# A change to a kernel

A Trainium2 kernel in raw Bass. Each change is traced through the code before it is run; then its result is given, and at the end why.

## The inputs

From the reference program:

~~~python
D_MODEL = 1024
BATCH = 1
SEQ = 256
DEPTH = 2
F32 = jnp.float32
PLE_DIM = 256
EPS = 1e-6
NEG = -1e30
TINY = 1e-30
SSD_W = D_MODEL
SSD_HEAD_DIM = 64
SSD_H = SSD_W // SSD_HEAD_DIM
SSD_G = 2
SSD_HG = SSD_H // SSD_G
SSD_N = 128
SSD_CONV = 5
SSD_XBC = SSD_W + 2 * SSD_G * SSD_N
SSD_CHUNK = 64
HG_W = D_MODEL
HG_HEAD_DIM = 128
HG_H = HG_W // HG_HEAD_DIM
HG_CHUNK = 16
ML_W = D_MODEL
ML_HEAD_DIM = 128
ML_H = ML_W // ML_HEAD_DIM
ML_CHUNK = 64
N_BRANCH = 3
D_FF = 2816
FFN_CONV = 3
IN_SIZES = (SSD_W, SSD_XBC, 2 * SSD_H,
            HG_W, 2 * HG_W, HG_W, HG_W,
            ML_W, ML_W, ML_W, 2 * ML_H, 2 * ML_H, ML_W,
            N_BRANCH * D_MODEL)
N_IN = sum(IN_SIZES)
DEPTH_2 = 1
MIX_WIDTH = D_MODEL
ATTN_WIDTH = MIX_WIDTH // 2
POOL_WIDTH = MIX_WIDTH - ATTN_WIDTH
N_DIFF_HEADS = 4
DIFF_HEAD_DIM = ATTN_WIDTH // (2 * N_DIFF_HEADS)
DIFF_VALUE_DIM = 2 * DIFF_HEAD_DIM
ROT_DIM = DIFF_HEAD_DIM // 4
ROPE_THETA = 500000.0
Q_BLOCK = 128
TOP_K_IN_GROUP = 2
def setup_inputs(seed=0):
    out = dict(first_inputs(seed))
    for name, value in second_inputs(seed + 1).items():
        if name != "x":
            out[name + "_2"] = value
    return out
def setup_inputs(seed=0):
    import zlib
    import numpy as np
    out = dict(_drawn_inputs(seed))
    spreads = {}
    factors = {'ssd_d': 6.849,
     'ssd_norm_g': 3.826,
     'hg_lb_raw': 5.278,
     'hg_norm_g': 6.539,
     'ml_i_bias': 8.0,
     'ml_norm_g': 7.413,
     'norm_ffn_g': 2.998,
     'ffn_conv_b': 3.005,
     'norm1_g_2': 8.0,
     'lambda_q1_2': 8.0,
     'lambda_k1_2': 8.0,
     'lambda_q2_2': 3.501,
     'lambda_k2_2': 8.0,
     'subln_g_2': 8.0,
     'pool_scale_2': 4.29,
     'norm2_g_2': 6.824,
     'b_router_group_2': 8.0,
     'b_router_expert_2': 8.0,
     'final_g_2': 2.957}
    for name, (base, spread) in spreads.items():
        noise = np.random.default_rng([zlib.crc32(name.encode()), seed]).standard_normal(out[name].shape)
        drawn = base * np.exp(spread * noise) if base else spread * noise
        out[name] = jnp.asarray(drawn.astype(out[name].dtype))
    for name, factor in factors.items():
        out[name] = (out[name] * factor).astype(out[name].dtype)
    return out
~~~

## The kernel

This version passes the check below. Parts that the changes do not touch are left out, as marked.

~~~python
from contextlib import ExitStack
import numpy as np
import concourse.bass as bass
from concourse import mybir
F32 = mybir.dt.float32
U32 = mybir.dt.uint32
F32R = mybir.dt.float32r
I32 = mybir.dt.int32
ONE_BITS = 0x3F800000
ALU = mybir.AluOpType
ACT = mybir.ActivationFunctionType
AX_X = mybir.AxisListType.X
P = 128
D = 1024
S = 256
KC = D // P
T = S // P
DEPTH = 2
EPS = 1e-6
NEG = -1e30
TINY = 1e-30
LN_FLOOR = 2.0 ** -60
SSD_H, HG_H, ML_H = 16, 8, 8
SSD_CONV, FFN_CONV = 5, 3
FF = 2816
HG_DELAY = 1
FC = FF // P
UC = 2 * P
UNIT = KC * UC
RING = 4
ERING = 6
GBANKS = 3
KINDS = (["rows"] + ["z"] * 4 + ["xbc"] * 6 + ["hf"] * 8 + ["hq"] * 4 + ["hi"] * 4 + ["hg"] * 4
# ... lines 34 to 36 left out
OF = {k: KINDS.index(k) for k in dict.fromkeys(KINDS)}
PAIRS1 = 3
ADA1 = len(KINDS)
KINDS = KINDS + ["ada"] * (2 * PAIRS1)
UNITS = len(KINDS)
# ... lines 42 to 54 left out
ORDER = unit_order()
POS = {n: at for at, n in enumerate(ORDER)}
# ... lines 57 to 74 left out
USE, USES = bank_uses()
EARLY = [n for n, kind in enumerate(KINDS) if kind in ("z", "xbc", "hf", "hq", "hi", "hg")]
MID = [n for n, kind in enumerate(KINDS) if kind in ("gh", "gm", "bh", "bm", "out")][2:]
SPLIT = EARLY + MID + [n for n, kind in enumerate(KINDS) if kind in ("up", "down")]
SPLITS = len(SPLIT)
NTH_SPLIT = {n: i for i, n in enumerate(SPLIT)}
assert UNITS % RING == 0 and USES % GBANKS == 0
USES_PER_BANK = USES // GBANKS
PAR = {}
# ... lines 84 to 89 left out
NPAR = _at
CON = {}
# ... lines 92 to 96 left out
NCON = _at
HEADS2, HD2 = 4, 64
GROUPS, PER_GROUP = 4, 8
EXPERTS = GROUPS * PER_GROUP
LAMBDA_INIT = 0.8 - 0.6
ADA_UNITS = 6 * D // UC
PAIRS2 = ADA_UNITS // 2 - DEPTH * PAIRS1
ADA_FIRST = 6
WIN2 = ADA_FIRST
WOUT2 = WIN2 + 8 + 2 * PAIRS2 - ADA_FIRST
ROUTER = WOUT2 + 4
MOE = ROUTER + 1
UNITS2 = MOE + EXPERTS * 6
ALL_UNITS = DEPTH * UNITS + UNITS2
# ... lines 111 to 117 left out
SLOTS = 64
# ... lines 119 to 124 left out
WIN_ORDER = (6, 7, 0, 1, 2, 3, 4, 5)
def moe_order():
    out = [(0, j) for j in range(4)]
    for e in range(1, EXPERTS):
        out += [(e, j) for j in range(4)] + [(e - 1, 4), (e - 1, 5)]
    return out + [(EXPERTS - 1, 4), (EXPERTS - 1, 5)]
# ... lines 131 to 158 left out
    def put(name, a):
        c[:, CON[name]:CON[name] + a.shape[1]] = a
# ... lines 161 to 175 left out
    def __init__(self, sem, per_layer, credit=0):
        self.sem, self.per, self.credit = sem, per_layer, credit
    def at(self, lay, n):
        return lay * self.per + (self.credit + n)
class Steps:
    def __init__(self, eng, sem):
        self.eng, self.sem, self.n = eng, sem, 0
    def done(self, ins):
        ins.then_inc(self.sem, 1)
        self.n += 1
    def wait(self, back=0):
        self.eng.wait_ge(self.sem, self.n - back)
def program(nc, stream, par_d, con_d, x_d, par2_d, con2_d, out, upto=None):
    ctx = ExitStack()
    with ctx:
        def sb(name, shape, dt=F32):
            return ctx.enter_context(nc.sbuf_tensor(name, shape, dt))
        def sem(name):
            return ctx.enter_context(nc.semaphore(name))
        with nc.sbuf_tensor("ring", [P, RING, UNIT], F32) as ring, nc.sbuf_tensor("arena", [P, 130, S], F32) as arena:
            pass
        ring_r = sb("ring_r", [P, RING, UNIT], F32R)
        as_r, at = {}, 0
# ... lines 199 to 204 left out
        with nc.sbuf_tensor("u", [P, KC, S], F32) as u:
            pass
        u_r = sb("u_r", [P, KC, S], F32R)
# ... lines 208 to 225 left out
        def chunks(at, n):
            return arena[:, at:at + n, :]
        def chunks_r(at, n):
            first = max(a for a in as_r if a <= at)
            return as_r[first][:, at - first:at - first + n, :]
        def flat_r(at, n):
            return chunks_r(at, n).rearrange("p c s -> p (c s)")
        def flat(at, n):
            return arena[:, at:at + n, :].rearrange("p c s -> p (c s)")
        Z, XBC, XTOK, CB = 0, 8, 20, 28
        SE = (32, 35)
        SW = (38, 40, 16, 18)
        SPREAD, MSPREAD = (66, 68, 70, 72), (24, 26, 28, 30)
        HF, HQ, HV, HG, HK, HVT = 42, 58, 66, 74, 82, 98
        HE = (8, 16)
        HATT, HSMALL = 24, 41
        MQ, MK, MO, MERGED = 106, 114, 66, 122
        MVT, ME, MA, HSUM, GH, GM = 32, (51, 54), (82, 85), 98, 88, 8
        HID, FT, PLE, PLG = 8, (98, 100), 42, 50
        WHI, UHI, HIDHI = (58, 66, 74), 82, 102
        WHI1, ULO1 = (106, 114, 122), 90
        WHI2, UHI2, YHHI, YMHI, MGHI = (0, 42, 74), 16, (114, 116, 118, 96), 24, 114
        SQ = 106
        Q2, K2, V2, U2, V2T, O2, P2 = 0, 4, 8, 12, 16, 20, 24
        PADA, PADB, EA, WA, WAT, RD = 28, 33, (38, 42), (46, 48), (50, 52), 54
        HIDE, SG2, WB = (8, 12), 16, 20
        MEMBER, ADA = RD + 3, (60, 62)
        ADA_L = (40, 96, 16)
        UTOK, PICK, WS, PICKW, XE, SGE, HSE, HTE, YE, WNOW = 0, 8, 24, 58, 98, 106, 108, 110, 112, (56, 57)
        MORE_SLOTS = 74
        CON2_AT, PAR2_AT = 114, 121
        banks = [ctx.enter_context(nc.psum_tensor(f"bank{i}", [P, 512], F32)) for i in range(8)]
        G, A = banks[:GBANKS], banks[GBANKS:]
        E4 = G + [A[4]]
        ident = con[:, CON["ident"]:CON["ident"] + P]
        ones = con[:, CON["ones"]:CON["ones"] + P]
        mtmp = arena[0:8, XTOK:XTOK + 6, :].rearrange("p (i d) s -> p i d s", d=2)
        rtmp = arena[0:96, XTOK + 6:XTOK + 8, :]
        v2tok = flat(V2T, 4).rearrange("p (i n) -> p i n", i=T)
        xtok = flat(XTOK, 8).rearrange("p (i n) -> p i n", i=T)
        hvtok = flat(HVT, 8).rearrange("p (i n) -> p i n", i=T)
        hatt = flat(HATT, 8).rearrange("p (i a s) -> p i a s", i=T, a=4)
        mvtok = flat(MVT, 9)[:, 0:T * 8 * 129].rearrange("p (i a e) -> p i a e", i=T, a=8)
        hsum = flat(HSUM, 8).rearrange("p (i a e) -> p i a e", i=T, a=8)
        def high(n):
            return flat_r(high_at(n), KC)
        def high_at(n):
            i = NTH_SPLIT[n]
            if i < len(EARLY):
                return WHI1[i % 3]
            i -= len(EARLY)
            return WHI2[i % 3] if i < len(MID) else WHI[(i - len(MID)) % 3]
        def high_before(n):
            return [m for m in SPLIT if m < n and high_at(m) == high_at(n)][-1:]
        def halves(at, b):
            return chunks(at, 16).rearrange("p (d h) s -> p d (h s)", d=2)[:, :, 4 * b * S:4 * (b + 1) * S]
        def small_f(b):
            return flat((HE[1], MERGED)[b], KC).rearrange("p (d n) -> p d n", d=2)
        def half(x, m, which):
            return x.rearrange("p (n two m) -> p n two m", two=2, m=m)[:, :, which, :]
        def cn(name, a, b):
            return con[:, CON[name] + a:CON[name] + b]
        def pc(name, i=0):
            return par[:, PAR[name] + i:PAR[name] + i + 1]
        def c2(name, a, b):
            at = CON2[name]
            return flat(CON2_AT, 7)[:, at + a:at + b]
        def p2(name, i=0, n=1):
            at = PAR2[name]
            return flat(PAR2_AT, 3)[:, at + i:at + i + n]
        def signal(name, per_layer, credit=0):
            return Signal(sem(name), per_layer, credit)
# ... lines 298 to 301 left out
        unit_done = signal("unit_done", UNITS)
        freed = [signal(f"bank{i}_read", USES_PER_BANK) for i in range(GBANKS)]
# ... lines 304 to 307 left out
        u_ready = signal("u_ready", 16)
# ... lines 309 to 329 left out
        SPREADS = (SSD_H + ML_H) // 4
# ... lines 331 to 345 left out
        HSTEPS = 18
# ... lines 347 to 374 left out
        whi_ok = signal("weights_high_ready", SPLITS)
        wlo_ok = signal("weights_low_ready", SPLITS)
        uhi_ok = signal("u_high_ready", 24)
        ulo_ok = signal("u_low_ready", 6)
# ... lines 379 to 405 left out
        B2 = DEPTH * UNITS
        def done2(m):
            return unit_done.sem, B2 + m + 1
        def landed2(m):
            return landed[m % RING], 16 * ((B2 + m) // RING + 1)
        def e_slot(m):
            n = m % ERING
            if n < ERING - RING:
                return flat(MORE_SLOTS + 8 * n, 8)
            return ring[:, (B2 + MOE + n - (ERING - RING)) % RING, :]
        def use2(m):
            if m < WOUT2:
                k = m - WIN2
                return k % GBANKS, UB2 + 1 + k // GBANKS
            return ((2, 5), (0, 4), (1, 5), (2, 6))[m - WOUT2][0], UB2 + ((2, 5), (0, 4), (1, 5), (2, 6))[m - WOUT2][1]
        UB2 = DEPTH * USES_PER_BANK
        PAIR_BANK = ((0, UB2), (1, UB2), (2, UB2), (2, UB2 + 3), (1, UB2 + 4), (2, UB2 + 4))
        def pair2(n):
            return 2 * n if 2 * n < ADA_FIRST else 2 * n + 8
        def q_unit(j):
            return WIN2 + WIN_ORDER.index(j)
        G2 = (UB2 + 5, UB2 + 6, UB2 + 7)
        def evac(lay, unit):
            k = USE[unit]
            s = freed[k % GBANKS]
            return s.sem, s.at(lay, k // GBANKS + 1)
        def last(kind):
            return OF[kind] + KINDS.count(kind) - 1
# ... lines 434 to 531 left out
        SECOND = ("ada", "attn", "dense")
# ... lines 533 to 548 left out
        PAIRS = EXPERTS // 2
        rows_d = nc.dram_tensor("rows_scratch", (SSD_H + ML_H, 2 * S), F32, kind="Internal").ap()
# ... lines 551 to 609 left out
        def _(pe):
            RHS = {"bs": Z}
            NEED = {"bs": (ys_fin, 1)}
            HILO = {"bm": (YMHI, MO), "out": (MGHI, MERGED)}
            LATE = {OF["bm"]: 4, OF["out"]: 6}
            FIRST = {EARLY[0]: 0, MID[0]: 1, OF["bh"]: 2, OF["bm"]: 3, OF["out"]: 4, OF["up"]: 5}
# ... lines 616 to 730 left out
            def ada_products(w, m, b):
                for k in range(2):
                    for g in range(4):
                        mm = pe.matmul(G[b][32 * g:32 * g + 32, m * UC:(m + 1) * UC],
                                       mod[:, 64 + 2 * g + k:65 + 2 * g + k].broadcast_to([P, 32]), w[:, 2 * g + k, :],
                                       start=(k == 0), stop=(k == 1))
                mm.then_inc(unit_done.sem, 1)
            def ada_columns(n, b, at):
                pe.wait_ge(ada_cp, n + 1)
                for c in range(4):
                    mm = pe.matmul(G[b][:, c:c + 1], flat(at, 2)[:, c * P:(c + 1) * P], cn("quarters", 0, 1),
                                   start=True, stop=True)
                mm.then_inc(ada_mm, 1)
            def turn(src, done, lay, wait):
                for q in range(4):
                    for c in range(4):
                        mm = pe.transpose(A[q][:, c * P:(c + 1) * P],
                                          src[:, q % 2 * 4 + c, q // 2 * P:(q // 2 + 1) * P], ident)
                    mm.then_inc(done.sem, 1)
            def item(kind, k, lay):
# ... lines 751 to 838 left out
                elif kind == "hgB":
# ... lines 840 to 843 left out
                    elif k == 0:
                        pe.wait_ge(hsilu.sem, hsilu.at(lay, 1))
                        pe.wait_ge(yln.sem, yln.at(lay, 1))
                        pe.wait_ge(y_cp.sem, y_cp.at(lay, 8))
                        pe.wait_ge(*evac(lay, last("hi")))
                        pe.wait_ge(*evac(lay, last("hi") - 1))
                    e = HE[k % 2]
                    if l <= 5:
# ... lines 852 to 913 left out
                                mm = pe.transpose(A[q][:, a * S + i * P:a * S + (i + 1) * P], hsum[:, i, 2 * q + a, :], ident)
                        mm.then_inc(mhT.sem, 1)
            def norm2(n):
                for c in range(KC):
                    if c % 2 == 0:
                        pe.wait_ge(sq_ready.sem, sq_ready.at(DEPTH, 4 * (n - 1) + c // 2 + 1))
                    mm = pe.matmul(A[4][:, 0:S], ones, arena[:, SQ + c, :], start=(c == 0), stop=(c == KC - 1))
                mm.then_inc(ss_ready.sem, 1)
            def gemm2(m, x):
                b, before = use2(m)
                pe.wait_ge(*landed2(m))
                pe.wait_ge(freed[b].sem, before)
                w = ring[:, m % RING, :].rearrange("p (k m) -> p k m", k=KC)
                for c in range(2):
                    for k in range(KC):
                        if m == WIN2 and c == 0:
                            pe.wait_ge(u_ready.sem, u_ready.at(DEPTH, KC + k + 1))
                        mm = pe.matmul(G[b][:, c * S:(c + 1) * S], w[:, k, c * P:(c + 1) * P], x[:, k, :],
                                       start=(k == 0), stop=(k == KC - 1))
                mm.then_inc(unit_done.sem, 1)
            pe.wait_ge(con_in, 16)
            for lay in range(n_layers):
                for kind, k in sched:
                    item(kind, k, lay)
            if not second:
                return
            def ada_pair(n):
                b, before = PAIR_BANK[n]
                pe.wait_ge(freed[b].sem, before)
                for m in range(2):
                    pe.wait_ge(*landed2(pair2(n) + m))
                    ada_products(ring[:, (pair2(n) + m) % RING, :].rearrange("p (k m) -> p k m", k=KC), m, b)
            def ada_cols2(n):
                ada_columns(DEPTH * PAIRS1 + n, PAIR_BANK[n][0], ADA[n % 2])
            ada_pair(0)
            norm2(1)
            pe.wait_ge(lam_in, 1)
            pe.matmul(A[3][:, 0:2], con[0:64, CON["ones"]:CON["ones"] + P], small[0:64, 0:2], start=True, stop=True)\
                .then_inc(lam_mm, 1)
            ada_pair(1)
            ada_cols2(0)
            ada_pair(2)
            ada_cols2(1)
            norm2(2)
            if upto == "ada":
                return
            for m in range(WIN2, WIN2 + 8):
                gemm2(m, u)
                if m == WIN2:
                    ada_cols2(2)
                if m in (WIN2 + 5, WIN2 + 6):
                    n = m - WIN2 - 5
                    pe.wait_ge(pool_d, 1)
                    if n:
                        pe.wait_ge(pool_fin, 1)
                    for g in (2 * n, 2 * n + 1):
                        mm = pe.matmul(A[4][:, g % 2 * S:g % 2 * S + S], p2("w_pool", g * P, P), arena[:, RD + g, :],
                                       start=True, stop=True)
                    mm.then_inc(pool_mm, 1)
            ada_pair(3)
            for q in range(4):
                b, before = use2(q_unit(q))
                pe.wait_ge(freed[b].sem, before + 1)
                for c in range(2):
                    mm = pe.matmul(A[q][:, c * S:(c + 1) * S], c2("rot", 0, P), arena[:, Q2 + 2 * q + c, :],
                                   start=True, stop=True)
                mm.then_inc(rope_mm, 1)
            for q in range(2):
                b, before = use2(q_unit(4 + q))
                pe.wait_ge(freed[b].sem, before + 1)
            ada_cols2(3)
            pe.wait_ge(rope_ok, 2)
# ... lines 986 to 990 left out
            def scores(hd):
                if hd < 2:
                    pe.wait_ge(rope_ok, 4)
                    pe.wait_ge(v2T_cp, 2)
                else:
                    pe.wait_ge(sc_exp, 4 * (hd - 1))
                for i in range(T):
                    for c in range(2):
                        r = slice(64 * c, 64 * c + 64)
                        mm = pe.matmul(A[hd % 2 * 2 + c][:, i * S:(i + 1) * S], arena[r, Q2 + hd, i * P:(i + 1) * P],
                                       arena[r, K2 + hd, :], start=True, stop=True)
                mm.then_inc(sc_ok, 1)
# ... lines 1003 to 1028 left out
            def out_products(m, ks, first, last):
                b, before = use2(m)
                if first:
                    pe.wait_ge(*landed2(m))
                    pe.wait_ge(freed[b].sem, before)
                w = ring[:, m % RING, :].rearrange("p (k m) -> p k m", k=KC)
                for c in range(2):
                    for k in ks:
                        mm = pe.matmul(G[b][:, c * S:(c + 1) * S], w[:, k, c * P:(c + 1) * P], arena[:, O2 + k, :],
                                       start=(first and c == 0 and k == ks[0]), stop=(last and k == ks[-1]), skip_group_check=True)
                if last:
                    mm.then_inc(unit_done.sem, 1)
            pool, heads = range(4, KC), range(4)
            out_products(WOUT2, pool, True, False)
# ... lines 1043 to 1053 left out
            if upto == "attn":
                return
            pe.wait_ge(*landed2(ROUTER))
            w = ring[:, ROUTER % RING, :].rearrange("p (k m) -> p k m", k=KC)
            for i in range(T):
                o = A[0][:, i * 64:i * 64 + 36]
                for k in range(KC):
                    if i == 0:
                        pe.wait_ge(u_ready.sem, u_ready.at(DEPTH, 2 * KC + k + 1))
                    pe.matmul(o, u[:, k, i * P:(i + 1) * P], w[:, k, 0:36], start=(k == 0), stop=False)
                mm = pe.matmul(o, con[0:1, CON["ones"]:CON["ones"] + P], p2("b_route", 0, 36)[0:1], start=False, stop=True)
            mm.then_inc(unit_done.sem, 1)
            for q in range(4):
                for c in range(4):
# ... lines 1068 to 1100 left out
            def pick_tokens(q, n):
                if n or not isinstance(q, int) or q:
                    pe.wait_ge(x_cp, q * 2 + n)
                for c in range(4):
                    for i in range(T):
                        mm = pe.matmul(G[1][:, c * P:(c + 1) * P], utok[:, i, (4 * n + c) * P:(4 * n + c + 1) * P],
                                       pick2[:, i, q, :], start=(i == 0), stop=(i == T - 1))
                mm.then_inc(x_mm, 1)
# ... lines 1109 to 1124 left out
            def slot_turn(r, c):
                pe.wait_ge(hs_ok, r + (c + 1))
                if c or not isinstance(r, int):
                    pe.wait_ge(ht_cp, r + c)
                for k in range(4):
                    mm = pe.matmul(A[4][:, k * SLOTS:(k + 1) * SLOTS], flat(HSE, 2)[0:SLOTS, k * P:(k + 1) * P],
                                   ident[0:SLOTS, 0:SLOTS], start=True, stop=True)
                mm.then_inc(ht_mm, 1)
# ... lines 1133 to 1146 left out
            def slot_sum(r, c):
                pe.wait_ge(ye_cp, r + (c + 1))
                pe.wait_ge(wn_cp, r + (c + 1))
                start = isinstance(r, int) and c == 0
                for n in range(4):
                    for g in range(2):
                        ch = 4 * g + n
                        row = slice(64 * g, 64 * g + 64)
                        mm = pe.matmul(A[ch // 2][:, ch % 2 * S:ch % 2 * S + S], flat(YE, 2)[row, n * P:(n + 1) * P],
                                       arena[row, WNOW[c % 2], :], start=(start and n % 2 == 0), stop=False, skip_group_check=True)
                mm.then_inc(s_sum, 1)
# ... lines 1158 to 1246 left out
        def _(act):
# ... lines 1248 to 1296 left out
            def prime():
                act.activation(small[:, 255:256], eps[:, 0:1], ACT.Ln)
            def rstd_of(src, log, out, n, ready):
                st.done(act.activation(log, src, ACT.Ln, scale=1.0 / n, bias=eps[:, 0:1]))
                st.wait()
                act.activation(out, log, ACT.Exp, scale=-0.5).then_inc(ready.sem, 1)
            def ada_read(n, b, done, at):
                act.wait_ge(*done)
                act.activation(flat(at, 2), G[b][:, :], ACT.Copy).then_inc(ada_cp, 1)
            def keep_h(lay):
                act.activation(h[:].rearrange("p c s -> p (c s)"), flat(PLG, KC), ACT.Copy)
            def ada_item(k, lay):
                n = ADA1 + 2 * k + 1
                ada_read(lay * PAIRS1 + k, USE[n] % GBANKS, (unit_done.sem, unit_done.at(lay, POS[n] + 1)), ADA_L[k])
            def item(kind, k, lay):
# ... lines 1312 to 1315 left out
                elif kind == "norm":
# ... lines 1317 to 1328 left out
                    for j in range(4):
                        act.wait_ge(u_ready.sem, u_ready.at(lay, KC * k + 2 * j + 2))
                        act.activation(flat_r(UHI + 2 * j, 2), u[:, 2 * j:2 * j + 2, :].rearrange("p c s -> p (c s)"),
                                       ACT.Copy).then_inc(uhi_ok.sem, 1)
                elif kind == "square":
                    act.wait_ge(*evac(lay, OF["out"] + k))
# ... lines 1335 to 1341 left out
                elif kind == "xsplit":
# ... lines 1343 to 1348 left out
                    elif k == 4:
                        act.wait_ge(unit_done.sem, unit_done.at(lay, POS[last("bh")] + 1))
                    for j in pieces:
                        if k == 2:
# ... lines 1353 to 1357 left out
                        x = u[:, 2 * j:2 * j + 2, :].rearrange("p c s -> p (c s)") if k == 1 else flat(src + 2 * j, 2)
                        act.activation(flat_r(dst[j] if k == 2 else dst + 2 * j, 2), x, ACT.Copy).then_inc(uhi_ok.sem, 1)
                elif kind == "lb":
                    act.wait_ge(par_in, 16 * (lay + 1))
# ... lines 1362 to 1411 left out
                elif kind == "ho":
                    for n in (2 * k, 2 * k + 1):
                        act.wait_ge(ho_ok.sem, ho_ok.at(lay, n + 1))
                        act.activation(flat(HQ + 2 * n, 2), A[4][:, :], ACT.Copy).then_inc(ho_cp.sem, 1)
                elif kind == "hnorm":
                    act.wait_ge(ho_cp.sem, ho_cp.at(lay, 4))
# ... lines 1418 to 1441 left out
                elif kind in ("split", "hi"):
                    i = NTH_SPLIT[k]
                    act.wait_ge(landed[POS[k] % RING], 16 * (lay * (UNITS // RING) + POS[k] // RING + 1))
                    for m in high_before(k):
                        act.wait_ge(unit_done.sem, unit_done.at(lay, POS[m] + 1))
                    if i == len(EARLY):
                        act.wait_ge(unit_done.sem, unit_done.at(lay, POS[last("bs")] + 1))
                    elif i == len(EARLY) + 1:
                        act.wait_ge(yh_fin.sem, yh_fin.at(lay, 1))
                    elif i == len(EARLY) + 2:
                        act.wait_ge(yh_fin.sem, yh_fin.at(lay, 1))
                    elif i == len(EARLY) + len(MID):
                        act.wait_ge(unit_done.sem, unit_done.at(lay, POS[last("bh")] + 1))
                    act.activation(high(k), ring[:, POS[k] % RING, :], ACT.Copy).then_inc(whi_ok.sem, 1)
                elif kind == "hsplit":
                    act.wait_ge(hid_ok.sem, hid_ok.at(lay, k + 1))
# ... lines 1458 to 1462 left out
            def norm2(n):
                x = h[:].rearrange("p c s -> p (c s)")
                for j in range(4):
                    if n == 1:
                        act.wait_ge(h_new.sem, h_new.at(DEPTH - 1, j + 1))
                        x = flat(PLG, KC)
                    elif n == 2:
                        act.wait_ge(u_ready.sem, u_ready.at(DEPTH, 2 * j + 2))
                    elif n == 3:
                        act.wait_ge(freed[use2(WOUT2 + j)[0]].sem, use2(WOUT2 + j)[1] + 1)
                    if j == 2:
                        prime()
                    act.activation(flat(SQ + 2 * j, 2), x[:, j * 512:(j + 1) * 512], ACT.Square).then_inc(sq_ready.sem, 1)
                act.wait_ge(ss_ready.sem, ss_ready.at(DEPTH, n))
                rstd_of(A[4][:, 0:S], rstd[:, 0, 0, :], rstd[:, 1, 0, :], D, rs_ready)
            def modulate2(n):
                for c in range(KC):
                    act.wait_ge(ur_ready.sem, ur_ready.at(n - 2, c // 2 + 1))
                    scale, shift = ((48, 0), (56, 24))[n - 2]
                    act.activation(u[:, c, :], u[:, c, :], ACT.Identity, scale=mod[:, scale + c:scale + c + 1],
                                   bias=mod[:, shift + c:shift + c + 1]).then_inc(u_ready.sem, 1)
            act.dma_start(h[:].rearrange("p c s -> p (c s)"), x_d).then_inc(x_in, 16)
            act.wait_ge(eps_set, 1)
            act.wait_ge(par2_in, 16)
            act.activation(mod[:, 64:72], mod[:, 64:72], ACT.Silu).then_inc(cs_ok, 1)
            for lay in range(n_layers):
                for kind, k in sched:
                    item(kind, k, lay)
            if not second:
                return
            def ada_read2(n):
                if n >= 2:
                    act.wait_ge(ada_mm, DEPTH * PAIRS1 + n - 1)
                ada_read(DEPTH * PAIRS1 + n, PAIR_BANK[n][0], done2(pair2(n) + 1), ADA[n % 2])
            norm2(1)
            ada_read2(0)
            ada_read2(1)
            act.wait_ge(lam_mm, 1)
            act.activation(small[:, 2:4], A[3][:, 0:2], ACT.Exp).then_inc(lam_exp, 1)
            ada_read2(2)
            norm2(2)
            modulate2(2)
            if upto == "ada":
                return
            for m in range(WIN2, WIN2 + 8):
                act.wait_ge(*done2(m))
                b, before = use2(m)
                act.activation(flat(Q2 + 2 * WIN_ORDER[m - WIN2], 2), G[b][:, :], ACT.Copy).then_inc(freed[b].sem, 1)
            ada_read2(3)
            ada_read2(4)
            def exps(hd):
                act.wait_ge(sc_max, hd + 1)
                for i in range(T):
                    for c in range(2):
                        n = 4 * (hd % 2) + 2 * c + i
                        act.activation(arena[:, EA[hd % 2] + 2 * c + i, :], A[hd % 2 * 2 + c][:, i * S:(i + 1) * S], ACT.Exp,
                                       scale=HD2 ** -0.5, bias=small[:, 8 + n:9 + n],
                                       accum_out=small[:, 16 + n:17 + n]).then_inc(sc_exp, 1)
            for hd in range(HEADS2):
                if hd >= 2:
                    act.wait_ge(w2_ok, hd - 1)
                if hd == 2:
                    ada_read2(5)
# ... lines 1526 to 1547 left out
            def dense():
                act.wait_ge(*done2(MOE + 3))
                for j in range(4):
                    act.activation(arena[:, SG2 + j, :], E4[j][:, 0:S], ACT.Silu).then_inc(gate_ok, 1)
                with act.Fori(0, EXPERTS - 1) as e:
                    act.wait_ge(unit_done.sem, e * 6 + (B2 + MOE + 8))
                    for j in range(4):
                        act.wait_ge(hide_ok, e * 4 + (j + 1))
                        act.activation(arena[:, SG2 + j, :], E4[j][:, 0:S], ACT.Silu).then_inc(gate_ok, 1)
            def slots_in(q, n):
                act.wait_ge(x_mm, q * 2 + (n + 1))
                act.activation(flat(XE + 2 * n, 2), G[1][:, :], ACT.Copy).then_inc(x_cp, 1)
            def gate(r, c):
                act.wait_ge(unit_done.sem, r * 6 + (B2 + MOE + (6 * c + 2 if c or not isinstance(r, int) else 4)))
                if c or not isinstance(r, int):
                    act.wait_ge(hs_ok, r + c)
                act.activation(flat(SGE, 2)[0:SLOTS], G[0][0:SLOTS, :], ACT.Silu).then_inc(sg_ok, 1)
            def outputs(r, c):
                act.wait_ge(unit_done.sem, r * 6 + (B2 + MOE + (6 * c + 10 if c < EXPERTS - 1 else 6 * EXPERTS)))
                if c or not isinstance(r, int):
                    act.wait_ge(ye_cp, r + c)
                act.activation(flat(YE, 2), G[2][:, :], ACT.Copy).then_inc(ye_cp, 1)
            def compact():
                slots_in(0, 0)
                slots_in(0, 1)
                gate(0, 0)
                for q in range(PAIRS):
                    act.wait_ge(ws_mm, q + 1)
                    act.activation(flat(WS + 2 * q, 2), A[q % 4][:, :], ACT.Copy).then_inc(ws_cp, 1)
                gate(0, 1)
                slots_in(1, 0)
# ... lines 1579 to 1601 left out
        def _(dve):
            st = Steps(dve, dve_step)
            V = nc.vector
# ... lines 1605 to 1622 left out
            def unit(lay, n):
# ... lines 1624 to 1633 left out
                if kind == "up":
                    dve.wait_ge(center.sem, center.at(lay, 6 + j + 1))
                    taps(lay, n, FFN_CONV, "fconv_w", (j, j + FC), (FT[j % 2], FT[j % 2] + 1))
                    return
                dve.wait_ge(unit_done.sem, unit_done.at(lay, POS[n] + 1))
                bank, f = G[USE[n] % GBANKS], freed[USE[n] % GBANKS]
                if kind in ("out", "down"):
# ... lines 1641 to 1658 left out
            def decay_args(k, lay, e, spread, col, ready):
                w, row = flat(e, 3), flat(spread, 2)
                for i, d, lo, hi, at, mask in ((0, 0, 0, 256, 0, cn("mf", 0, 256)), (0, 1, 0, 128, 256, cn("mb", 128, 256)),
                                               (1, 0, 128, 256, 384, cn("mf", 0, 128)), (1, 1, 0, 256, 512, cn("mb", 0, 256))):
                    ins = stt(w[:, at:at + hi - lo], row[:, d * S + lo:d * S + hi], ntok[:, i, col(d):col(d) + 1], mask,
                              ALU.add, ALU.min)
                ins.then_inc(ready.sem, 1)
            def clamp(h):
                for c in (h, h + 8):
                    ts(arena[:, HK + c, :], arena[:, HK + c, :], lb[:, 1, c:c + 1], None, ALU.mult)
                    ins = ts(arena[:, HF + c, :], arena[:, HF + c, :], lb[:, 1, c:c + 1], lb[:, 0, c:c + 1],
                             ALU.mult, ALU.add)
                st.done(ins)
            def clamp_tails(b):
                st.wait()
                st.done(ts(small_f(b), halves(HF, b), TINY, LN_FLOOR, ALU.max, ALU.min))
                st.wait()
                ts(halves(HF, b), halves(HF, b), LN_FLOOR, None, ALU.max).then_inc(hclamp.sem, 1)
            def item(kind, k, lay):
# ... lines 1678 to 1955 left out
                elif kind in ("mlcentre", "mlscale"):
# ... lines 1957 to 1960 left out
                    if kind == "mlcentre":
# ... lines 1962 to 1965 left out
                        st.wait()
                        tt(x, x, b, ALU.subtract).then_inc(mcen.sem, 1)
                    else:
                        dve.wait_ge(msq.sem, msq.at(lay, k + 1))
# ... lines 1970 to 1983 left out
                elif kind in ("split", "lo"):
                    dve.wait_ge(whi_ok.sem, whi_ok.at(lay, NTH_SPLIT[k] + 1))
                    w = ring[:, POS[k] % RING, :]
                    tt(ring_r[:, POS[k] % RING, :], w, high(k).bitcast(F32), ALU.subtract).then_inc(wlo_ok.sem, 1)
                elif kind == "hsplit":
                    dve.wait_ge(hhi_ok.sem, hhi_ok.at(lay, k + 1))
                    x = arena[:, HID + k, :]
                    tt(flat_r(HID + k, 1), x, flat_r(HIDHI + k, 1).bitcast(F32), ALU.subtract).then_inc(hlo_ok.sem, 1)
                elif kind == "hid":
                    dve.wait_ge(silu_ok.sem, silu_ok.at(lay, k + 1))
# ... lines 1994 to 2002 left out
            def norm2(n, scale, shift):
                dve.wait_ge(rs_ready.sem, rs_ready.at(DEPTH, n))
                if shift is None:
                    for c in range(KC):
                        ins = stt(h[:, c, :] if n == 1 else arena[:, c, :], (chunks(PLG, KC) if n == 1 else h)[:, c, :], p2(scale, c),
                                  rstd[:, 1, 0, :], ALU.mult, ALU.mult)
                        if n == 1:
                            ins.then_inc(u_ready.sem, 1)
                    if n != 1:
                        ins.then_inc(y2_fin, 1)
                    return
                for j in range(4):
                    tt(u[:, 2 * j:2 * j + 2, :], h[:, 2 * j:2 * j + 2, :], rstd[:, 1, 0:1, :].broadcast_to([P, 2, S]), ALU.mult)\
                        .then_inc(ur_ready.sem, 1)
# ... lines 2017 to 2024 left out
            for k in range(PAIRS1):
                dve.wait_ge(*evac(DEPTH - 1, ADA1 + 2 * k))
            st.done(tt(mod[:, 0:24], mod[:, 0:24], p2("b_ada", 0, 24), ALU.add))
            st.wait()
# ... lines 2029 to 2031 left out
            st.done(tt(small[0:64, 0:1], lam[0:64, 0:1], lam[0:64, 1:2], ALU.mult))
            tt(small[0:64, 1:2], lam[0:64, 2:3], lam[0:64, 3:4], ALU.mult).then_inc(lam_in, 1)
            def ada_keep2(n):
                b, at = PAIR_BANK[n][0], DEPTH * PAIRS1 * 4 + 4 * n
                dve.wait_ge(ada_mm, DEPTH * PAIRS1 + n + 1)
                tt(mod[:, at:at + 4], G[b][:, 0:4], p2("b_ada", at, 4), ALU.add).then_inc(freed[b].sem, 1)
            norm2(1, "fin1_g", None)
            dve.wait_ge(lam_exp, 1)
            st.done(tt(small[:, 4:5], small[:, 3:4], small[:, 2:3], ALU.subtract))
            st.wait()
            st.done(ts(mod[:, 72:73], small[:, 4:5], -LAMBDA_INIT, None, ALU.add))
            st.wait()
            ada_keep2(0)
            ada_keep2(1)
            norm2(2, 48, 0)
            ada_keep2(2)
            if upto == "ada":
                return
            for j in (6, 7):
                b, before = use2(q_unit(j))
                dve.wait_ge(freed[b].sem, before + 1)
            W = S + 16
            pa = flat(PADA, 5)[:, 0:4 * W].rearrange("p (g w) -> p g w", g=4)
            pb = flat(PADB, 5)[:, 0:4 * W].rearrange("p (g w) -> p g w", g=4)
            st.done(V.memset(pa[:, :, 0:8], 0.0))
            st.done(V.memset(pa[:, :, W - 8:W], 0.0))
            st.done(V.tensor_copy(pa[:, :, 8:8 + S], chunks(U2, 4)))
            st.wait()
            st.done(tt(pb[:, :, 1:W], pa[:, :, 0:W - 1], pa[:, :, 1:W], ALU.add))
            st.wait()
            src, dst, lo = pb, pa, 1
            for g in range(4):
                st.done(tt(arena[:, RD + g, :], src[:, g, 8:8 + S], c2("cnt", g * S, (g + 1) * S), ALU.mult))
                st.wait()
                ins = tt(arena[:, RD + g, :], arena[:, RD + g, :], arena[:, U2 + g, :], ALU.subtract)
                if g == 3:
                    ins.then_inc(pool_d, 1)
                    break
                st.done(ins)
                k = 1 << g
                hi = W - lo if g else W
                st.done(tt(dst[:, g + 1:4, lo + k:hi - k], src[:, g + 1:4, lo:hi - 2 * k], src[:, g + 1:4, lo + 2 * k:hi], ALU.add))
                st.wait()
                src, dst, lo = dst, src, lo + k
            for n in range(2):
                dve.wait_ge(pool_mm, n + 1)
                for g in (2 * n, 2 * n + 1):
                    ins = ts(arena[:, P2 + g, :], A[4][:, g % 2 * S:g % 2 * S + S], p2("pool_s", g), None, ALU.mult)
                ins.then_inc(pool_fin, 1)
            for q in range(4):
                dve.wait_ge(rope_mm, q + 1)
                x = chunks(Q2 + 2 * q, 2)
                t = chunks(PADA + 2 * q, 2)
                sin, cos = (c2(n, 0, S).rearrange("p (c s) -> p c s", c=1).broadcast_to([P, 2, S]) for n in ("sin", "cos"))
                st.done(tt(t, A[q][:, :].rearrange("p (c s) -> p c s", c=2), sin, ALU.mult))
                st.done(tt(x, x, cos, ALU.mult))
                st.wait()
                tt(x, x, t, ALU.add).then_inc(rope_ok, 1)
            ada_keep2(3)
            for i in range(T):
                dve.wait_ge(v2T, i + 1)
                V.tensor_copy(v2tok[:, i, :], A[i][:, :]).then_inc(v2T_cp, 1)
            def maxima(hd):
                dve.wait_ge(sc_ok, hd + 1)
                if hd >= 2:
                    dve.wait_ge(w2_ok, hd - 1)
                n = 4 * (hd % 2)
                for c in range(2):
                    ins = V.tensor_reduce(small[:, 24 + n + 2 * c:26 + n + 2 * c],
                                          A[hd % 2 * 2 + c][:, :].rearrange("p (c s) -> p c s", c=2), AX_X, ALU.max)
                st.done(ins)
                st.wait()
                ts(small[:, 8 + n:12 + n], small[:, 24 + n:28 + n], -(HD2 ** -0.5), None, ALU.mult).then_inc(sc_max, 1)
            def weights(hd):
                n = 4 * (hd % 2)
                dve.wait_ge(sc_exp, 4 * (hd + 1))
# ... lines 2108 to 2122 left out
            def turned(hd):
                dve.wait_ge(w2T, hd + 1)
                if hd >= 2:
                    dve.wait_ge(o2_ok, hd - 1)
                V.tensor_copy(flat(WAT[hd % 2], 2), A[4][:, :]).then_inc(w2T_cp, 1)
# ... lines 2128 to 2137 left out
            for n in (3, 4, 5):
                dve.wait_ge(freed[PAIR_BANK[n][0]].sem, PAIR_BANK[n][1] + 1)
            st.done(stt(mod[:, 56:64], mod[:, 32:40], 1.0, p2("n2_g", 0, 8), ALU.add, ALU.mult))
            for hd in range(HEADS2):
# ... lines 2142 to 2144 left out
            for m in range(WOUT2, ROUTER):
                b, before = use2(m)
                dve.wait_ge(*done2(m))
                for c in range(2):
                    n = 2 * (m - WOUT2) + c
                    ins = stt(h[:, n, :], G[b][:, c * S:(c + 1) * S], mod[:, 16 + n:17 + n], h[:, n, :], ALU.mult, ALU.add)
                ins.then_inc(freed[b].sem, 1)
            norm2(3, 56, 24)
            if upto == "attn":
                return
            dve.wait_ge(*done2(ROUTER))
            lg = flat(RD, 1)[:, 0:T * 36].rearrange("p (i n) -> p i n", i=T)
            st.done(V.tensor_copy(lg, A[0][:, 0:128].rearrange("p (i n) -> p i n", i=T)[:, :, 0:36]))
            st.wait()
            scr = flat(RD + 1, 2)
            def view(at, *dims):
                n = int(np.prod(dims))
                v = scr[:, at:at + T * n]
                if len(dims) == 1:
                    return v.rearrange("p (i a) -> p i a", i=T)
                return v.rearrange("p (i a b) -> p i a b", i=T, a=dims[0])
            def op(ins):
                st.done(ins)
                st.wait()
            def first_max(x, n, at):
                mx, t, mn, oh = view(at, 1), view(at + 2, n), view(at + 2 + 2 * n, 1), view(at + 4 + 2 * n, n)
                io = c2("iota", 0, n).rearrange("p (i n) -> p i n", i=1).broadcast_to([P, T, n])
                op(V.tensor_reduce(mx, x, AX_X, ALU.max))
                op(tt(t, x, mx.broadcast_to([P, T, n]), ALU.is_equal))
                op(stt(t, t, -100.0, io, ALU.mult, ALU.add))
                op(V.tensor_reduce(mn, t, AX_X, ALU.min))
                op(ts(mn, mn, 100.0, None, ALU.add))
                op(tt(oh, io, mn.broadcast_to([P, T, n]), ALU.is_equal))
                return mx, oh
            gl = lg[:, :, 0:4]
            gmx, goh = first_max(gl, 4, 0)
            tt(small[:, 0:8].rearrange("p (i n) -> p i n", i=T), gl, gmx.broadcast_to([P, T, 4]), ALU.subtract).then_inc(r_sh, 1)
            el = lg[:, :, 4:36].rearrange("p i (g j) -> p i g j", g=4)
            pr = view(40, 4, 8)
# ... lines 2184 to 2189 left out
            m2, oh2 = first_max(rest, 8, 200)
            tt(small[:, 16:18].rearrange("p (i n) -> p i n", i=T), m2, m1, ALU.subtract).then_inc(r_sh, 1)
            dve.wait_ge(r_exp, 2)
            op(V.tensor_reduce(small[:, 20:22], small[:, 8:16].rearrange("p (i n) -> p i n", i=T), AX_X, ALU.add))
# ... lines 2194 to 2197 left out
            def col(at):
                return small[:, at:at + 2].rearrange("p (i n) -> p i n", i=T).broadcast_to([P, T, 8])
# ... lines 2200 to 2247 left out
            def hidden(e, parity):
                for j in range(4):
                    dve.wait_ge(gate_ok, e * 4 + (j + 1))
                    o = arena[:, HIDE[parity] + j, :]
                    if j < 3:
                        tt(o, arena[:, SG2 + j, :], E4[j][:, S:2 * S], ALU.mult).then_inc(freed[j].sem, 1)
                        dve.wait_ge(freed[j].sem, e + (G2[j] + 1))
                    else:
                        tt(o, arena[:, SG2 + j, :], E4[j][:, S:2 * S], ALU.mult).then_inc(e4_freed, 1)
                        dve.wait_ge(e4_freed, e + 1)
                    tt(o, o, wb[:, e, :], ALU.mult).then_inc(hide_ok, 1)
            wb = chunks(WB, EXPERTS)
            def slot_hidden(r, c):
                dve.wait_ge(sg_ok, r + (c + 1))
                if c or not isinstance(r, int):
                    dve.wait_ge(ht_mm, r + c)
                tt(flat(HSE, 2)[0:SLOTS], flat(SGE, 2)[0:SLOTS], G[0][64:64 + SLOTS, :], ALU.mult).then_inc(hs_ok, 1)
            def slot_turned(r, c):
                dve.wait_ge(ht_mm, r + (c + 1))
                V.tensor_copy(flat(HTE, 1), A[4][:, 0:4 * SLOTS]).then_inc(ht_cp, 1)
                if c >= 2 or not isinstance(r, int):
                    dve.wait_ge(s_sum, r + (c - 1))
                V.tensor_copy(arena[:, WNOW[c % 2], :], ws[:, r + c, :]).then_inc(wn_cp, 1)
# ... lines 2271 to 2304 left out
def units(w):
    n = w.shape[1]
    return w.reshape(KC, P, n // UC, UC).transpose(2, 1, 0, 3).reshape(n // UC, P, UNIT)
def units_by_token(w):
    return w.reshape(2, 4, P, 2, 512).transpose(3, 0, 2, 1, 4).reshape(4, P, UNIT)
def by_channel(v):
    return v.reshape(-1, P).T
# ... lines 2312 to 2314 left out
    seg, at = {}, 0
# ... lines 2316 to 2333 left out
def layer_parameters(i, lay):
    par = np.zeros((P, NPAR), np.float32)
    def put(name, a):
        par[:a.shape[0], PAR[name]:PAR[name] + a.shape[1]] = a
# ... lines 2338 to 2354 left out
    put("lb_mask", np.tile(np.array([[1.0, float(lay >= 1)]], np.float32), (P, 1)))
# ... lines 2356 to 2372 left out
    def put(name, a):
        par[:a.shape[0], PAR2[name]:PAR2[name] + a.shape[1]] = a
# ... lines 2375 to 2384 left out
def kernel(**inputs):
# ... lines 2386 to 2398 left out
    args = [nc.dram_tensor(name, a.shape, F32, kind="ExternalInput").ap() for name, a in arrays.items()]
    out = nc.dram_tensor("out", (P, KC * S), F32, kind="ExternalOutput").ap()
# ... lines 2401 to 2404 left out
~~~

## The check

Each version is built for the chip and then run in the instruction-level simulator with its race detector on. The run must end, and the outputs must be finite and agree with the reference within bounds. A version can fail by a data race, a semaphore race, a deadlock, NaN or inf, wrong values, a read of memory that it has not written, or a refusal by the build. The simulator fills memory that was never written with NaN and refuses most reads of bytes that still belong to an earlier tile.

## Change 1, to the kernel above

~~~diff
--- before.py
+++ after.py
@@ -254,6 +254,7 @@
         UTOK, PICK, WS, PICKW, XE, SGE, HSE, HTE, YE, WNOW = 0, 8, 24, 58, 98, 106, 108, 110, 112, (56, 57)
         MORE_SLOTS = 74
         CON2_AT, PAR2_AT = 114, 121
+        W2HI, U2HI = (64, 90), 106
         banks = [ctx.enter_context(nc.psum_tensor(f"bank{i}", [P, 512], F32)) for i in range(8)]
         G, A = banks[:GBANKS], banks[GBANKS:]
         E4 = G + [A[4]]
@@ -926,10 +927,28 @@
                 w = ring[:, m % RING, :].rearrange("p (k m) -> p k m", k=KC)
                 for c in range(2):
                     for k in range(KC):
-                        if m == WIN2 and c == 0:
-                            pe.wait_ge(u_ready.sem, u_ready.at(DEPTH, KC + k + 1))
                         mm = pe.matmul(G[b][:, c * S:(c + 1) * S], w[:, k, c * P:(c + 1) * P], x[:, k, :],
                                        start=(k == 0), stop=(k == KC - 1))
+                mm.then_inc(unit_done.sem, 1)
+            def split2(m):
+                i = m - WIN2
+                b, before = use2(m)
+                pe.wait_ge(whi_ok.sem, whi_ok.at(DEPTH, i + 1))
+                pe.wait_ge(freed[b].sem, before)
+                whi, wlo = (x.rearrange("p (k m) -> p k m", k=KC) for x in (flat_r(W2HI[i % 2], KC), ring_r[:, m % RING, :]))
+                uhi = chunks_r(U2HI, KC)
+                for part in ("hi", "weights", "u") if i == 0 else ("hi", "u", "weights"):
+                    if part == "weights":
+                        pe.wait_ge(wlo_ok.sem, wlo_ok.at(DEPTH, i + 1))
+                    elif part == "u" and i == 0:
+                        pe.wait_ge(ulo_ok.sem, ulo_ok.at(DEPTH, 1))
+                    for c in range(2):
+                        for k in range(KC):
+                            if part == "hi" and i == c == 0 and k % 2 == 0:
+                                pe.wait_ge(uhi_ok.sem, uhi_ok.at(DEPTH, k // 2 + 1))
+                            mm = pe.matmul(G[b][:, c * S:(c + 1) * S], (wlo if part == "weights" else whi)[:, k, c * P:(c + 1) * P],
+                                           (u_r if part == "u" else uhi)[:, k, :], start=(part == "hi" and c == k == 0),
+                                           stop=(part == ("u" if i == 0 else "weights") and k == KC - 1), skip_group_check=True)
                 mm.then_inc(unit_done.sem, 1)
             pe.wait_ge(con_in, 16)
             for lay in range(n_layers):
@@ -958,7 +977,7 @@
             if upto == "ada":
                 return
             for m in range(WIN2, WIN2 + 8):
-                gemm2(m, u)
+                split2(m)
                 if m == WIN2:
                     ada_cols2(2)
                 if m in (WIN2 + 5, WIN2 + 6):
@@ -1481,6 +1500,14 @@
                     scale, shift = ((48, 0), (56, 24))[n - 2]
                     act.activation(u[:, c, :], u[:, c, :], ACT.Identity, scale=mod[:, scale + c:scale + c + 1],
                                    bias=mod[:, shift + c:shift + c + 1]).then_inc(u_ready.sem, 1)
+                    if n == 2 and c % 2:
+                        act.wait_ge(u_ready.sem, u_ready.at(DEPTH, KC + c + 1))
+                        act.activation(flat_r(U2HI + c - 1, 2), u[:, c - 1:c + 1, :].rearrange("p c s -> p (c s)"), ACT.Copy)\
+                            .then_inc(uhi_ok.sem, 1)
+                        if c == 3:
+                            high2(0)
+                if n == 2:
+                    high2(1)
             act.dma_start(h[:].rearrange("p c s -> p (c s)"), x_d).then_inc(x_in, 16)
             act.wait_ge(eps_set, 1)
             act.wait_ge(par2_in, 16)
@@ -1494,6 +1521,12 @@
                 if n >= 2:
                     act.wait_ge(ada_mm, DEPTH * PAIRS1 + n - 1)
                 ada_read(DEPTH * PAIRS1 + n, PAIR_BANK[n][0], done2(pair2(n) + 1), ADA[n % 2])
+            def high2(i):
+                m = WIN2 + i
+                act.wait_ge(*landed2(m))
+                if i >= 2:
+                    act.wait_ge(*done2(m - 2))
+                act.activation(flat_r(W2HI[i % 2], KC), ring[:, m % RING, :], ACT.Copy).then_inc(whi_ok.sem, 1)
             norm2(1)
             ada_read2(0)
             ada_read2(1)
@@ -1507,6 +1540,8 @@
             for m in range(WIN2, WIN2 + 8):
                 act.wait_ge(*done2(m))
                 b, before = use2(m)
+                if m < WIN2 + 6:
+                    high2(m - WIN2 + 2)
                 act.activation(flat(Q2 + 2 * WIN_ORDER[m - WIN2], 2), G[b][:, :], ACT.Copy).then_inc(freed[b].sem, 1)
             ada_read2(3)
             ada_read2(4)
@@ -2047,6 +2082,18 @@
             ada_keep2(2)
             if upto == "ada":
                 return
+            def low2(i):
+                m = WIN2 + i
+                dve.wait_ge(whi_ok.sem, whi_ok.at(DEPTH, i + 1))
+                tt(ring_r[:, m % RING, :], ring[:, m % RING, :], flat_r(W2HI[i % 2], KC).bitcast(F32), ALU.subtract)\
+                    .then_inc(wlo_ok.sem, 1)
+            low2(0)
+            for j in range(4):
+                dve.wait_ge(uhi_ok.sem, uhi_ok.at(DEPTH, j + 1))
+                ins = tt(u_r[:, 2 * j:2 * j + 2, :], u[:, 2 * j:2 * j + 2, :], chunks_r(U2HI + 2 * j, 2).bitcast(F32), ALU.subtract)
+            ins.then_inc(ulo_ok.sem, 1)
+            low2(1)
+            low2(2)
             for j in (6, 7):
                 b, before = use2(q_unit(j))
                 dve.wait_ge(freed[b].sem, before + 1)
@@ -2061,6 +2108,7 @@
             st.wait()
             src, dst, lo = pb, pa, 1
             for g in range(4):
+                low2(3 + g)
                 st.done(tt(arena[:, RD + g, :], src[:, g, 8:8 + S], c2("cnt", g * S, (g + 1) * S), ALU.mult))
                 st.wait()
                 ins = tt(arena[:, RD + g, :], arena[:, RD + g, :], arena[:, U2 + g, :], ALU.subtract)
@@ -2073,6 +2121,7 @@
                 st.done(tt(dst[:, g + 1:4, lo + k:hi - k], src[:, g + 1:4, lo:hi - 2 * k], src[:, g + 1:4, lo + 2 * k:hi], ALU.add))
                 st.wait()
                 src, dst, lo = dst, src, lo + k
+            low2(7)
             for n in range(2):
                 dve.wait_ge(pool_mm, n + 1)
                 for g in (2 * n, 2 * n + 1):
~~~

### Trace

1. The diff, hunk by hunk:
 - New names `W2HI = (64, 90)`, `U2HI = 106`: arena chunks 64-71, 90-97, 106-113.
 - PE: `gemm2` loses its `u_ready` wait. New `split2` reads W2HI, `ring_r`, U2HI and `u_r`, waits on `whi_ok`, `wlo_ok`, `uhi_ok`, `ulo_ok`, `freed`, and writes G[b].
 - PE loop over WIN2..WIN2+7: `gemm2(m, u)` becomes `split2(m)`.
 - ACT `modulate2`: four copies of `u` into U2HI, plus `high2(0)` at c == 3 and `high2(1)` at the end.
 - ACT: definition of `high2`, ring slot to W2HI, with `whi_ok`.
 - ACT evacuation loop: `high2(m - WIN2 + 2)` before each of the first six bank copies.
 - DVE: `low2` defined after `ada_keep2(2)`; then `low2(0)`, four `u_r` subtractions, `low2(1)`, `low2(2)`.
 - DVE pooling loop: `low2(3 + g)`; after the loop `low2(7)`.

2. Numbers. DEPTH = 2, PAIRS1 = 3, ADA_UNITS = 24, PAIRS2 = 12 - 6 = 6, WIN2 = 6, WOUT2 = 6 + 8 + 12 - 6 = 20. The eight units are 6..13, in ring slots 2, 3, 0, 1, 2, 3, 0, 1; UNITS is a multiple of RING, so B2 does not shift them.

3. Memory for the new halves. Do 64-71, 90-97 or 106-113 meet live data? Second-part names nearby are ADA at 60-63, RD at 54-57, PLG at 50-57, MORE_SLOTS at 74-89, CON2 at 114-120 and PAR2 at 121-123: none overlaps. SQ is also 106-113. ACT writes squares there in `norm2(2)` and then waits `ss_ready.at(DEPTH, 2)`, which PE raises on its last matmul reading SQ. `modulate2` starts after that, so U2HI overwrites consumed squares. This closes. The map `as_r` behind `chunks_r` is left out, so its extents are not judged.

4. Operand types. The copies write F32R tensors, the subtractions read them through `.bitcast(F32)` and write `ring_r` or `u_r`, and both PE operands are F32R. `flat_r(W2HI[i % 2], KC)` is 2048 wide and equals UNIT. The shapes agree.

5. `has_written` on bank G[b]. `start` is true only at part "hi", c == k == 0. The Trainium skill's PSUM page says this clears the whole bank over the written quadrants, so the second column half overwrites on its first write and later parts add. For i = 0 the order is hi, weights, u, with stop in "u"; otherwise hi, u, weights, with stop in "weights". The sums are complete.

6. ACT progress for unit 6. `high2(0)` waits `landed2(6)`, whose slot 2 was used by unit 2, consumed by `ada_pair(1)`. `high2(1)` waits unit 7, whose slot 3 was used by unit 3, also in `ada_pair(1)`. Neither waits on a later PE instruction in the printed code. The `u_ready` wait before each U2HI copy at c = 1, 3, 5, 7 asks for counts 10, 12, 14, 16 beyond DEPTH * 16: 8 from `norm2(1)` and c + 1 from `modulate2`. The removed PE wait is covered through `uhi_ok`.

7. PE entering `split2(6)`. i = 0, b = 0, before = UB2 + 1, met by `ada_keep2(0)`. `whi_ok.at(2, 1)` is met by `high2(0)`. Part "hi" runs with `uhi_ok.at(2, 1..4)`. The next part is "weights": `pe.wait_ge(wlo_ok.sem, wlo_ok.at(DEPTH, i + 1))`, that is 2 * SPLITS + 1. Which instruction supplies it? The layer instructions in branch `("split", "lo")` supply the SPLITS per layer; the one beyond is `low2(0)` on DVE.

8. Can DVE reach `low2(0)`? Its order is `ada_keep2(0)`, `ada_keep2(1)`, `norm2(2, 48, 0)`, `ada_keep2(2)`, `low2(0)`. `ada_keep2(2)` begins with `dve.wait_ge(ada_mm, DEPTH * PAIRS1 + n + 1)`, which is 6 + 2 + 1 = 9.

9. Who raises `ada_mm` to 9? `ada_columns(n, ...)` raises it by one per call. The layers give 6, agreeing with the base in `ada_cols2` and with ACT's wait `DEPTH * PAIRS1 + n - 1`. PE then runs `ada_cols2(0)` for 7 and `ada_cols2(1)` for 8, both before `norm2(2)`. The third, `ada_cols2(2)`, stands in `for m in range(WIN2, WIN2 + 8): split2(m); if m == WIN2: ada_cols2(2)`, so it follows `split2(6)` on the same PE stream. The value stays at 8 while PE sits in `split2(6)`.

10. Is there an escape from this cycle? PE waits in "weights" for `low2(0)`; DVE cannot issue `low2(0)` until it passes the wait for 9; 9 comes from a PE instruction behind that PE wait. A wait on an engine's stream holds all that follows it, so neither side moves. ACT cannot help: it increments neither `wlo_ok` nor `ada_mm`, and would block at `act.wait_ge(*done2(6))` in any case. Before the change `gemm2(6)` needed only `landed2`, `freed` and `u_ready`, and the last came from `norm2(2)` and `modulate2`, both ahead of the blocked `ada_keep2(2)`, so the old placement of `ada_cols2(2)` was harmless. The added `wlo_ok` edge closes the loop. The `ulo_ok` wait of the same unit closes it a second time, since those subtractions also follow `ada_keep2(2)`.

11. Remaining places, briefly. W2HI reuse: `high2(i)` for i >= 2 waits `done2(m - 2)`, which follows PE's "weights" part and so also `low2(i - 2)`; safe. Ring reuse: unit m + 4 needs unit m done, after both halves are made; ACT's `high2(m - WIN2 + 2)` runs after `done2(m)`, so no later load is blocked by it. DVE's `low2(3 + g)` needs `whi_ok` for units 9..12, given in ACT's iterations 7..10, while `dve.wait_ge(freed[b].sem, before + 1)` for j = 6, 7 concerns units 6 and 7, ahead of those. No second cycle is visible there.

12. Weighing. Memory, shapes, accumulation flags and buffer reuse hold as printed. The cycle of steps 7 to 10 holds on every schedule: PE stuck at `wlo_ok` = 2 * SPLITS + 1, DVE stuck at `ada_mm` = 9. It arises before any output is written, so the forecast is a deadlock at the first attention input unit.

Verdict before the run: it deadlocks (chance of passing: 3 in 100).

### Result

The version deadlocked.

~~~text
DeadlockException: Deadlock detected!
simulate(): machine quiescent with 48 timeline(s) still parked — deadlock:
  core 0 I-11272: parked on SemWait { wait: SyncWait { sync_type: semaphore, id: 194, ant_name: Some("weights_low_ready"), wait_mode: sem_ge_imm, wait_value: Some(165), wait_reg: None }, receive_overhead_ns: 29 }
  cor
~~~

## Trying a fix

Steps 7 to 10 found it. The printed park on `weights_low_ready` at 165 is step 7's wait: 2 * SPLITS + 1 with SPLITS = 82. `ada_cols2(2)` must precede `split2(WIN2)` on PE; the message is cut before any `ada_mm` line.

~~~diff
--- before.py
+++ after.py
@@ -977,8 +977,7 @@
             if upto == "ada":
                 return
+            ada_cols2(2)
             for m in range(WIN2, WIN2 + 8):
                 split2(m)
-                if m == WIN2:
-                    ada_cols2(2)
                 if m in (WIN2 + 5, WIN2 + 6):
                     n = m - WIN2 - 5
~~~

`ada_cols2(2)` needs only `ada_cp` from `ada_read2(2)`, which ACT issues before its `norm2(2)`. `ada_mm` reaches 9, `ada_keep2(2)` passes and `low2(0)` follows. Bank 2 is then freed before unit 8. The pooling waits recount without a cycle: `low2(6)` precedes `pool_d`, and `high2(7)` needs only unit 11. The remaining risk lies in left-out lines: the extents in `as_r`, and the loader's order against the slots now rewritten. Chance of passing: 86 in 100.

The patched version passed the check.

The run confirms that the cycle is gone; the patched version was not run on a chip. The patch cures the fault and keeps the split whole. It gives up only `ada_cols2(2)` running behind unit 6, and PE's `norm2(2)` already waits for ACT work after that `ada_cp`.

"must precede" is too strong: DVE's `ada_keep2(2)` could move behind `low2(0)` and the `ulo_ok` increment. "needs only unit 11" omits `landed2(13)`. "SPLITS = 82" was taken from the message, as `KINDS` is partly left out.

## Why change 1 failed

The rule, from the code, is that an in-order stream cannot supply an increment standing behind its own unmet wait.

In the first kernel `gemm2` needed nothing that DVE does after `ada_keep2(2)`, which protected the same placement.

A chip would hang too: the Trainium skill's page on debugging hangs names unsatisfiable semaphore waits as a cause.

The trace in hindsight. The forecast was right. Steps 7 to 10 decided it, step 9 above all: `ada_mm` stands at 8 until `split2(6)` ends.

Step 3 is false where it lists the nearby names and ends "none overlaps". The names it lists are clear of the new ranges, but the list is not complete. `SGE`, `HSE`, `HTE` and `YE` start at 106, 108, 110 and 112, inside `U2HI` 106-113. Their printed writes come later, in the expert part. `PICKW` starts at 58, below `W2HI[0]` at 64-71; its extent and its writes are in left-out lines. The step also passes over layer names such as `ADA_L[1]` at 96-97, inside `W2HI[1]` 90-97. PE has read those chunks by then, since ACT's `ada_read2(2)` waits for `ada_mm` to reach 7. For the left-out uses, the patched version's pass supports that no live data is lost.

Step 3 also leaves `as_r` unjudged, and step 9 infers the six layer increments of `ada_mm` because the layer calls are left out; the patched version's pass supports both. The second closure in step 10, through `ulo_ok`, is real, and the patched version opens it too, since PE no longer holds the ninth `ada_mm` increment behind either wait.

To carry over. When a step on one engine gains a wait on new work of another engine, check every earlier wait in that other engine's stream, and whether any is met only by an instruction behind the new wait.
